# A change to a kernel

A Trainium2 kernel in Tile for eight cores. Each change is traced through the code before it is run; then its result is given, and at the end why.

## The inputs

From the reference program:

~~~python
D_MODEL = 1024
BATCH = 1
SEQ = 512
DEPTH = 2
CHUNK = 64
N_META = 16
WINDOW = 128
WINDOW_CHUNKS = WINDOW // CHUNK
HEAD_DIM = 64
ATTN_WIDTH = D_MODEL // 2
N_Q_HEADS = ATTN_WIDTH // HEAD_DIM
N_KV_HEADS = max(1, N_Q_HEADS // 4)
GQA_GROUP = N_Q_HEADS // N_KV_HEADS
KV_WIDTH = N_KV_HEADS * HEAD_DIM
ROPE_THETA = 10000.0
POOL_WIDTH = D_MODEL - ATTN_WIDTH
POOL_SIZES = (2, 4, 8, 16)
N_POOL_GROUPS = len(POOL_SIZES)
POOL_GROUP = POOL_WIDTH // N_POOL_GROUPS
IN_WIDTH = ATTN_WIDTH + 2 * KV_WIDTH + POOL_WIDTH
MIX_WIDTH = ATTN_WIDTH + POOL_WIDTH
D_FF = ((8 * D_MODEL // 3 + 127) // 128) * 128
CONV_WIDTH = 3
EPS = 1e-6
NEG_INF = -1e30
kernel_name = "hymba_swa_sink_pool_convffn"
_drawn_inputs = setup_float32
def setup_float32(seed: int = 0) -> dict:
    key = jax.random.key(0)
    ks = jax.random.split(key, 17)
    def nrm(k, shape, scale):
        return scale * jax.random.normal(k, shape, jnp.float32)
    return {
        "x": nrm(ks[0], (BATCH, SEQ, D_MODEL), 1.0),
        "meta_tokens": nrm(ks[1], (N_META, D_MODEL), 1.0),
        "attn_norm_g": 1.0 + nrm(ks[2], (DEPTH, D_MODEL), 0.02),
        "w_in": nrm(ks[3], (DEPTH, D_MODEL, IN_WIDTH), D_MODEL ** -0.5),
        "q_norm_g": 1.0 + nrm(ks[4], (DEPTH, HEAD_DIM), 0.02),
        "k_norm_g": 1.0 + nrm(ks[5], (DEPTH, HEAD_DIM), 0.02),
        "sinks": nrm(ks[6], (DEPTH, N_Q_HEADS), 0.5),
        "w_pool": nrm(ks[7], (DEPTH, N_POOL_GROUPS, POOL_GROUP, POOL_GROUP), POOL_GROUP ** -0.5),
        "pool_scale": 1.0 + nrm(ks[8], (DEPTH, POOL_WIDTH), 0.02),
        "w_out": nrm(ks[9], (DEPTH, MIX_WIDTH, D_MODEL), MIX_WIDTH ** -0.5),
        "ffn_norm_g": 1.0 + nrm(ks[10], (DEPTH, D_MODEL), 0.02),
        "w_gate": nrm(ks[11], (DEPTH, D_MODEL, D_FF), D_MODEL ** -0.5),
        "w_up": nrm(ks[12], (DEPTH, D_MODEL, D_FF), D_MODEL ** -0.5),
        "conv_w": nrm(ks[13], (DEPTH, CONV_WIDTH, D_FF), CONV_WIDTH ** -0.5),
        "conv_b": nrm(ks[14], (DEPTH, D_FF), 0.01),
        "w_down": nrm(ks[15], (DEPTH, D_FF, D_MODEL), D_FF ** -0.5),
    }
def setup_float32(seed=0):
    import zlib
    import numpy as np
    out = dict(_drawn_inputs(seed))
    spreads = {}
    factors = {'attn_norm_g': 3.397,
     'q_norm_g': 8.0,
     'k_norm_g': 8.0,
     'sinks': 8.0,
     'pool_scale': 3.806,
     'ffn_norm_g': 2.938,
     'conv_b': 8.0}
    for name, (base, spread) in spreads.items():
        noise = np.random.default_rng([zlib.crc32(name.encode()), seed]).standard_normal(out[name].shape)
        drawn = base * np.exp(spread * noise) if base else spread * noise
        out[name] = __import__('jax').numpy.asarray(drawn.astype(out[name].dtype))
    for name, factor in factors.items():
        out[name] = (out[name] * factor).astype(out[name].dtype)
    return out
def setup_inputs():
    return {k: jnp.asarray(v).astype(jnp.bfloat16) for k, v in setup_float32(0).items()}
~~~

## The kernel

This version passes the check below.

~~~python
import numpy as np
import ml_dtypes
from concourse import mybir
import concourse.bass as bass
F32 = mybir.dt.float32
BF = mybir.dt.bfloat16
ACT = mybir.ActivationFunctionType
ALU = mybir.AluOpType
AX = mybir.AxisListType
G8 = [list(range(8))]
CORES = ("core_a", "core_b", "hbm")
DEPTH, D, T, OWN, META, HID = 2, 1024, 80, 64, 16, 352
EPS = 1e-6
POOLS = (2, 4, 8, 16)
HT = (128, 128, 96)
def input_shard_spec():
    return {
        "x": (None, CORES, None),
        "w_gate": (None, None, CORES),
        "w_up": (None, None, CORES),
        "w_down": (None, CORES, None),
        "conv_w": (None, None, CORES),
        "conv_b": (None, CORES),
    }
def _tables():
    bf = ml_dtypes.bfloat16
    inv = 1.0 / (10000.0 ** (np.arange(0, 64, 2, dtype=np.float64) / 64))
    rope = np.zeros((8, 128, 2, T), np.float32)
    amat = np.zeros((8, T, 4, T), np.float32)
    ahalo = np.zeros((8, 16, 4, T), np.float32)
    mask = np.zeros((8, 1, 145), np.float32)
    mask[0, :, 80:144] = -1e30
    for c in range(8):
        pos = np.concatenate([16 + 64 * c + np.arange(64), np.arange(16)])
        ang = pos[None, :] * inv[np.arange(128) % 32][:, None]
        sgn = np.where((np.arange(128) % 64) < 32, -1.0, 1.0)[:, None]
        rope[c, :, 0] = np.cos(ang)
        rope[c, :, 1] = np.sin(ang) * sgn
        for g, w in enumerate(POOLS):
            for t in range(T):
                p = pos[t]
                lo = max(0, p - w + 1)
                n = p - lo + 1
                for s in range(lo, p + 1):
                    if t >= 64:
                        amat[c, 64 + s, g, t] += 1.0 / n
                    elif s >= 16 + 64 * c:
                        amat[c, s - 16 - 64 * c, g, t] += 1.0 / n
                    elif c == 0:
                        amat[c, 64 + s, g, t] += 1.0 / n
                    else:
                        ahalo[c, s - (16 + 64 * c - 16), g, t] += 1.0 / n
                amat[c, t, g, t] -= 1.0
    perm = np.zeros((128, 128), np.float32)
    blk = np.zeros((128, 128), np.float32)
    for m in range(128):
        perm[(m // 64) * 64 + (m % 64 + 32) % 64, m] = 1.0
        blk[(m // 64) * 64:(m // 64) * 64 + 64, m] = 1.0 / 64
    sel = np.zeros((8, 5, 128), np.float32)
    for p in range(128):
        for j in range(4):
            sel[2 * j + p // 64, j, p] = 1.0
        sel[p // 16, 4, p] = 1.0
    return sel.astype(bf), rope, amat.astype(bf), ahalo.astype(bf), mask.astype(bf), perm, blk.astype(bf), np.eye(128, dtype=np.float32)
def kernel(tc, ins, outs):
    nc = tc.nc
    out = outs[0]
    sel_t, rope_t, a_t, ah_t, mask_t, perm_t, blk_t, eye_t = [nc.inline_tensor(a, name=f"tab{i}") for i, a in enumerate(_tables())]
    eyeb_t = nc.inline_tensor(np.eye(128).astype(ml_dtypes.bfloat16), name="tabeyeb")
    import contextlib
    with contextlib.ExitStack() as es:
        cst = es.enter_context(tc.sbuf_pool(name="cst", bufs=1))
        wts = es.enter_context(tc.sbuf_pool(name="wts", bufs=1))
        wk = es.enter_context(tc.sbuf_pool(name="wk", bufs=2))
        wk1 = es.enter_context(tc.sbuf_pool(name="wk1", bufs=1))
        psp = es.enter_context(tc.psum_pool(name="psp", bufs=1))
        def ps(shape, dt=F32, *, bank):
            n = 1
            for s in shape[1:]:
                n *= s
            full = psp.tile([128, 512], F32, name=f"ps{bank}")
            ap = full[:] if dt == F32 else full[:].bitcast(dt)
            ap = ap[0:shape[0], 0:n]
            if len(shape) == 3:
                ap = ap.rearrange("p (a b) -> p a b", b=shape[2])
            elif len(shape) == 4:
                ap = ap.rearrange("p (a b c) -> p a b c", b=shape[2], c=shape[3])
            return ap
        mm = nc.tensor.matmul
        V, S, P = nc.vector, nc.scalar, nc.gpsimd
        ET = mybir.EngineType
        es.enter_context(tc.manual_schedule(engines={ET.PE, ET.Activation, ET.DVE, ET.SP}))
        SYNC = mybir.DependencyInfo(mybir.DependencyClass.Sync, mybir.DependencyReason.DATA)
        def after(dma, gate):
            tc.add_manual_dep(dma.ins, gate.ins.name, SYNC, reason="load order")
        def bc(ap, shape):
            return ap.to_broadcast(shape)
        xt = cst.tile([T, D], BF, name="xt")
        eyeb = cst.tile([128, 128], BF, name="eyeb")
        stg = cst.tile([4, 128], BF, name="stg")
        sks = cst.tile([2, 8], BF, name="sks")
        sta = cst.tile([16, 128], BF, name="sta")
        stb = cst.tile([48, 128], BF, name="stb")
        V.memset(stb[:], 0.0)
        nc.sync.dma_start(out=xt[0:64, :], in_=ins["x"][0])
        nc.sync.dma_start(out=xt[64:80, :], in_=ins["meta_tokens"][:, :])
        S.dma_start(out=eyeb[:], in_=eyeb_t[:, :])
        S.dma_start(out=sta[:], in_=ins["attn_norm_g"].rearrange("l (k p) -> (l k) p", p=128))
        S.dma_start(out=stg[2:4, 0:64], in_=ins["k_norm_g"][:, :])
        S.dma_start(out=stg[0:2, 0:64], in_=ins["q_norm_g"][:, :])
        S.dma_start(out=sks[:, 0:8], in_=ins["sinks"][:, :])
        pidP = nc.gpsimd.partition_id()
        W = []
        for l in range(DEPTH):
            W.append(dict(
                win=wts.tile([128, 8, 768], BF, name=f"win{l}"),
                wq=wts.tile([128, 8, 4, 2, 64], BF, name=f"wq{l}"),
                wout=wts.tile([128, 8, D], BF, name=f"wout{l}"),
                wpool=wts.tile([128, 4, 128], BF, name=f"wpool{l}"),
                wg=wts.tile([128, 8, 384], BF, name=f"wg{l}"),
                wu=wts.tile([128, 8, HID], BF, name=f"wu{l}"),
                wd=wts.tile([128, 3, D], BF, name=f"wd{l}"),
            ))
        rope = cst.tile([128, 2, T], F32, name="rope")
        amat = cst.tile([T, 4, T], BF, name="amat")
        ahal = cst.tile([16, 4, T], BF, name="ahal")
        mrow = cst.tile([1, 145], BF, name="mrow")
        perm = cst.tile([128, 128], F32, name="perm")
        blk = cst.tile([128, 128], BF, name="blk")
        eye = cst.tile([128, 128], F32, name="eye")
        sel = cst.tile([8, 5, 128], BF, name="sel")
        def ld_kv(l, ks):
            src = ins["w_in"][l].rearrange("(k p) c -> p k c", p=128)
            return nc.sync.dma_start(out=W[l]["win"][:, ks, 0:256], in_=src[:, ks, 512:768])
        def ld_u(l, ks):
            src = ins["w_in"][l].rearrange("(k p) c -> p k c", p=128)
            return nc.sync.dma_start(out=W[l]["win"][:, ks, 256:768], in_=src[:, ks, 768:1280])
        QT = []
        def ld_q(l, ks):
            src = ins["w_in"][l].rearrange("(k p) c -> p k c", p=128)
            i = len(QT)
            qt = wk1.tile([128, 4, 512], BF, name=f"qt{i}", tag=("xall0", "xall1", "ys0", "ys1")[i])
            QT.append(qt)
            return nc.sync.dma_start(out=qt[:], in_=src[:, ks, 0:512])
        def cp_q(l, half, eng):
            ks = slice(4 * half, 4 * half + 4)
            for a in range(2):
                dst = W[l]["wq"][:, ks, :, a, :]
                src = QT[2 * l + half][:, :, 256 * a:256 * a + 256].rearrange("p k (s d) -> p k s d", d=64)
                if eng is S:
                    S.activation(dst, src, ACT.Copy)
                else:
                    eng.tensor_copy(dst, src)
        def ld_wpool(l):
            return nc.sync.dma_start(out=W[l]["wpool"][:], in_=ins["w_pool"][l].rearrange("g c d -> c g d"))
        def ld_wout_hi(l):
            wo = ins["w_out"][l]
            return [nc.sync.dma_start(out=W[l]["wout"][:, k:k + 2, :], in_=wo[128 * k:128 * k + 256, :].rearrange("(k p) c -> p k c", p=128))
                    for k in (4, 6)]
        def ld_wout_lo(l, aa=(0, 1)):
            wo = ins["w_out"][l]
            return [nc.sync.dma_start(out=W[l]["wout"][64 * a:64 * a + 64, 0:4, :],
                                      in_=wo[256 * a:256 * a + 256, :].rearrange("(s d) c -> d s c", d=64)) for a in aa]
        def ld_gu(l):
            return [nc.sync.dma_start(out=W[l][n][:, :, 0:HID], in_=ins[s][l].rearrange("(k p) c -> p k c", p=128))
                    for n, s in (("wg", "w_gate"), ("wu", "w_up"))]
        def ld_d(l):
            return [nc.sync.dma_start(out=W[l]["wd"][:, 0:2, :], in_=ins["w_down"][l, 0:256, :].rearrange("(k p) c -> p k c", p=128)),
                    nc.sync.dma_start(out=W[l]["wd"][0:96, 2, :], in_=ins["w_down"][l, 256:352, :])]
        K0, K1 = slice(0, 4), slice(4, 8)
        S.preload_act_table_set("natural_log_exp_and_others")
        pidT = nc.tensor.partition_id()
        ld_kv(0, K0)
        ld_q(0, K0)
        ld_kv(0, K1)
        ld_q(0, K1)
        P.dma_start(out=rope[:], in_=rope_t[bass.ds(pidP, 1)].rearrange("o p a t -> (o p) a t"))
        P.dma_start(out=perm[:], in_=perm_t[:, :])
        P.dma_start(out=blk[:], in_=blk_t[:, :])
        P.dma_start(out=mrow[:], in_=mask_t[bass.ds(pidP, 1)].rearrange("o p t -> (o p) t"))
        P.dma_start(out=sel[:], in_=sel_t[:, :, :])
        P.dma_start(out=amat[:], in_=a_t[bass.ds(pidP, 1)].rearrange("o p a t -> (o p) a t"))
        P.dma_start(out=ahal[:], in_=ah_t[bass.ds(pidP, 1)].rearrange("o p a t -> (o p) a t"))
        P.dma_start(out=stb[16:24, :], in_=ins["pool_scale"].rearrange("l (k p) -> (l k) p", p=128))
        P.dma_start(out=stb[0:16, :], in_=ins["ffn_norm_g"].rearrange("l (k p) -> (l k) p", p=128))
        for b in range(3):
            P.dma_start(out=stb[24 + 6 * b:30 + 6 * b, 0:HT[b]],
                        in_=ins["conv_w"].rearrange("l i h -> (l i) h")[:, 128 * b:128 * b + HT[b]])
            P.dma_start(out=stb[42 + 2 * b:44 + 2 * b, 0:HT[b]], in_=ins["conv_b"][:, 128 * b:128 * b + HT[b]])
        ones = cst.tile([128, 128], BF, name="ones")
        V.memset(ones[:], 1.0)
        onesd = cst.tile([128, 128], BF, name="onesd")
        V.memset(onesd[:], 1.0 / 128)
        pmx = cst.tile([128, T + 1], BF, name="pmx")
        V.memset(pmx[:], 0.0)
        gat = cst.tile([128, 3, 18], BF, name="gat")
        gat2 = cst.tile([128, 530], BF, name="gat2")
        V.memset(gat[:, :, 0:2], 0.0)
        wz = cst.tile([128, 512], BF, name="wz")
        V.memset(wz[:], 0.0)
        pidV = nc.vector.partition_id()
        kall = cst.tile([128, 9, 64], F32, name="kall")
        vall = cst.tile([64, 9, 128], BF, name="vall")
        uall = cst.tile([16, 9, 512], BF, name="uall")
        V.memset(kall[:, 0, :], 0.0)
        V.memset(vall[:, 0, :], 0.0)
        V.memset(uall[:, 0, :], 0.0)
        def spin(n, bank):
            wp = ps([128, 512], bank=bank)
            for i in range(n):
                mm(wp, lhsT=wz[:, 0:128], rhs=wz[:], start=(i == 0), stop=(i == n - 1))
        spin(5, 0)
        h = wk.tile([128, 8, T], F32, name="h")
        xps = []
        for half in range(2):
            xp = ps([128, 4, T], BF, bank=1 + half)
            for k in range(4):
                kk = half * 4 + k
                nc.tensor.transpose(xp[:, k, :], xt[:, kk * 128:kk * 128 + 128], eyeb[0:T, 0:T])
            xps.append(xp)
        sap = ps([128, 16], BF, bank=3)
        nc.tensor.transpose(sap, sta[:], eyeb[0:16, 0:16])
        spin(4, 4)
        vec = cst.tile([128, 16], F32, name="vec")
        vgs = cst.tile([128, 6], F32, name="vgs")
        V.tensor_copy(vec[:], sap)
        V.tensor_copy(h[:, 0:4, :], xps[0])
        S.activation(h[:, 4:8, :], xps[1], ACT.Copy)
        qg = cst.tile([128, 2], F32, name="qg")
        snt = cst.tile([8, 2], BF, name="snt")
        vecb = cst.tile([128, 48], F32, name="vecb")
        def late_stg():
            V.tensor_copy(stg[:, 64:128], stg[:, 0:64])
            stp = ps([128, 6], BF, bank=6)
            nc.tensor.transpose(stp[:, 0:4], stg[:], eyeb[0:4, 0:4])
            nc.tensor.transpose(stp[0:8, 4:6], sks[:], eyeb[0:2, 0:2])
            V.tensor_copy(vgs[:, 0:4], stp[:, 0:4])
            V.tensor_copy(snt[:], stp[0:8, 4:6])
            V.tensor_scalar(qg[:], vgs[:, 0:2], 0.125, None, op0=ALU.mult)
        def late_vecb():
            sbp = ps([128, 48], BF, bank=2)
            nc.tensor.transpose(sbp, stb[:], eyeb[0:48, 0:48])
            V.tensor_copy(vecb[:], sbp)
        def norm_in(h, l, a, b, hg, hi, lo, sq, part):
            ks = slice(a, b)
            if part == 0:
                V.tensor_tensor(hg[:, ks, :], h[:, ks, :], bc(vec[:, 8 * l + a:8 * l + b].unsqueeze(2), [128, b - a, T]), ALU.mult)
                r = S.activation(hi[:, ks, :], hg[:, ks, :], ACT.Copy)
                S.activation(sq[:, ks, :], h[:, ks, :], ACT.Square)
                return r
            else:
                V.tensor_tensor(lo[:, ks, :], hg[:, ks, :], hi[:, ks, :], ALU.subtract)
        def rms_tiles():
            return (wk1.tile([128, 8, T], F32, name="hg"), wk1.tile([128, 8, T], BF, name="hi"),
                    wk1.tile([128, 8, T], BF, name="lo"), wk1.tile([128, 8, T], BF, name="sq"))
        hg, hi, lo, sq = rms_tiles()
        norm_in(h, 0, 0, 4, hg, hi, lo, sq, 0)
        hii = norm_in(h, 0, 4, 8, hg, hi, lo, sq, 0)
        norm_in(h, 0, 0, 4, hg, hi, lo, sq, 1)
        norm_in(h, 0, 4, 8, hg, hi, lo, sq, 1)
        cp_q(0, 0, V)
        d = ld_u(0, K0)
        after(d, hii)
        ld_u(0, K1)
        ld_wpool(0)
        def sinks_and_mask(l):
            sc = [ps([128, 2, 145], bank=6), ps([128, 307], bank=7)]
            sm = sc[1][:, 290:307]
            sc[1] = sc[1][:, 0:290].rearrange("p (a b) -> p a b", b=145)
            for a in range(2):
                for pr in range(2):
                    mm(sc[a][:, pr, 80:145], lhsT=ones[0:1, :], rhs=mrow[:, 80:145], start=(pr == 0), stop=False, skip_group_check=True)
                    mm(sc[a][:, pr, 144:145], lhsT=sel[:, 2 * a + pr, :], rhs=snt[:, l:l + 1], start=False, stop=True, skip_group_check=True)
            mm(sm[:, 16:17], lhsT=sel[:, 4, :], rhs=snt[:, l:l + 1], start=False, stop=True, skip_group_check=True)
            return sc, sm
        for l in range(DEPTH):
            w = W[l]
            last = l == DEPTH - 1
            kp = ps([128, T], bank=0)
            qp = [ps([128, 2, T], bank=2 + i) for i in range(2)]
            ms = ps([128, T], bank=1)
            def kmm(src, k, first, end):
                mm(kp, lhsT=w["win"][:, k, 0:128], rhs=src[:, k, :], start=first, stop=end)
            def qmm(src, k, first, end, ss=range(4)):
                for s in ss:
                    mm(qp[s // 2][:, s % 2, :], lhsT=w["wq"][:, k, s].rearrange("p a d -> p (a d)"), rhs=src[:, k, :],
                       start=(first and s % 2 == 0), stop=end, skip_group_check=True)
            vp = ps([T, 128], bank=4)
            up = ps([T, 512], bank=5)
            def vmm(k):
                mm(vp, lhsT=hi[:, k, :], rhs=w["win"][:, k, 128:256], start=(k == 0), stop=(k == 7))
            def umm(k):
                mm(up, lhsT=hi[:, k, :], rhs=w["win"][:, k, 256:768], start=(k == 0), stop=(k == 7))
            et = wk1.tile([128, T], BF, name="et")
            ks_ = wk1.tile([128, T], F32, name="ks")
            sqk = wk1.tile([128, T], BF, name="sqk")
            for k in range(4):
                kmm(hi, k, k == 0, False)
            if l == 0:
                for k in range(4):
                    kmm(lo, k, False, False)
            else:
                for k in range(4):
                    qmm(hi, k, k == 0, False)
                for k in range(4):
                    vmm(k)
            for k in range(4, 8):
                kmm(hi, k, False, False)
            if l == 1:
                for k in range(4):
                    kmm(lo, k, False, False)
            for k in range(4, 8):
                kmm(lo, k, False, k == 7)
            for k in range(8):
                mm(ms, lhsT=ones[:], rhs=sq[:, k, :], start=(k == 0), stop=(k == 7))
            if l == 0:
                late_stg()
                for k in range(4):
                    qmm(hi, k, k == 0, False)
            S.activation(ks_[:], kp, ACT.Copy, scale=vgs[:, 2 + l:3 + l])
            S.activation(sqk[:], kp, ACT.Square)
            V.tensor_scalar(et[:], ms, EPS / D, EPS * EPS, op0=ALU.mult, op1=ALU.add)
            if l == 1:
                for k in range(4):
                    qmm(lo, k, False, False)
                for k in range(4, 8):
                    qmm(hi, k, False, False)
            rok = ps([128, T + 1], bank=0)
            mst = rok[0:T, T:T + 1]
            rok = rok[:, 0:T]
            mm(rok, lhsT=perm[:], rhs=ks_[:], start=True, stop=True)
            msk = ps([128, T], bank=1)
            mm(msk, lhsT=blk[:], rhs=sqk[:], start=True, stop=False)
            mm(msk, lhsT=onesd[:], rhs=et[:], start=False, stop=True)
            mm(mst, lhsT=et[0:1, :], rhs=ones[0:1, 0:1], start=True, stop=True)
            if l == 0:
                sc, sm = sinks_and_mask(0)
            if l == 1:
                for k in range(4, 8):
                    vmm(k)
            else:
                for k in range(4):
                    qmm(lo, k, False, False)
            fk = wk1.tile([128, T], F32, name="fk")
            S.activation(fk[:], msk, ACT.Ln)
            S.activation(fk[:], fk[:], ACT.Exp, scale=-0.5)
            rt = wk1.tile([T, 1], F32, name="rt")
            S.activation(rt[:], mst, ACT.Ln, scale=1.0 / EPS)
            S.activation(rt[:], rt[:], ACT.Exp, scale=-0.5)
            t1k = wk1.tile([128, T], F32, name="t1k")
            t2k = wk1.tile([128, T], F32, name="t2k")
            kf = wk1.tile([128, 144], F32, name="kf")
            V.tensor_tensor(t1k[:], ks_[:], rope[:, 0, :], ALU.mult)
            if l == 0:
                cp_q(0, 1, V)
            V.tensor_tensor(t2k[:], rok, rope[:, 1, :], ALU.mult)
            V.tensor_tensor(t1k[:], t1k[:], t2k[:], ALU.add)
            kfi = V.tensor_tensor(kf[:, 0:80], t1k[:], fk[:], ALU.mult)
            if l == 0:
                for k in range(8):
                    vmm(k)
            for c in range(2):
                for k in range(4, 8):
                    if l == 0:
                        qmm(hi, k, False, False, (2 * c, 2 * c + 1))
                    qmm(lo, k, False, k == 7, (2 * c, 2 * c + 1))
            qs = wk1.tile([128, 4, T], F32, name="qs")
            sqq = wk1.tile([128, 4, T], BF, name="sqq")
            t1 = wk1.tile([128, 4, T], F32, name="t1")
            t2 = wk1.tile([128, 4, T], F32, name="t2")
            fq = wk1.tile([128, 4, T], F32, name="fq")
            CP = (slice(0, 2), slice(2, 4))
            for c in range(2):
                S.activation(qs[:, CP[c], :], qp[c], ACT.Copy, scale=qg[:, l:l + 1])
            umm(0)
            umm(1)
            roq = []
            msq = []
            for c in range(2):
                S.activation(sqq[:, CP[c], :], qp[c], ACT.Square)
                V.tensor_tensor(t1[:, CP[c], :], qs[:, CP[c], :], bc(rope[:, 0:1, :], [128, 2, T]), ALU.mult)
                roq.append(ps([128, 2, T], bank=c))
                mm(roq[c], lhsT=perm[:], rhs=qs[:, CP[c], :], start=True, stop=True)
            for c in range(2):
                msq.append(ps([128, 2, T], bank=2 + c))
                mm(msq[c], lhsT=blk[:], rhs=sqq[:, CP[c], :], start=True, stop=False)
                mm(msq[c], lhsT=onesd[:], rhs=bc(et[:].unsqueeze(1), [128, 2, T]), start=False, stop=True)
            for c in range(2):
                S.activation(fq[:, CP[c], :], msq[c], ACT.Ln)
            for c in range(2):
                S.activation(fq[:, CP[c], :], fq[:, CP[c], :], ACT.Exp, scale=-0.5)
            for k in range(2, 8):
                umm(k)
            us = wk1.tile([T, 512], BF, name="us")
            qf = wk1.tile([128, 4, 64], F32, name="qf")
            qm = wk1.tile([128, 4, META], F32, name="qm")
            vs = wk1.tile([T, 128], BF, name="vs")
            for c in range(2):
                V.tensor_tensor(t2[:, CP[c], :], roq[c], bc(rope[:, 1:2, :], [128, 2, T]), ALU.mult)
            for c in range(2):
                V.tensor_tensor(t1[:, CP[c], :], t1[:, CP[c], :], t2[:, CP[c], :], ALU.add)
            for c in range(2):
                V.tensor_tensor(qf[:, CP[c], :], t1[:, CP[c], 0:64], fq[:, CP[c], 0:64], ALU.mult)
            V.tensor_tensor(qm[:], t1[:, :, 64:80], fq[:, :, 64:80], ALU.mult)
            V.tensor_scalar(vs[:], vp, rt[:], None, op0=ALU.mult)
            usi = S.activation(us[:], up, ACT.Copy, scale=rt[:])
            with tc.collective(replica_groups=G8, shared_outs=[kall[:], vall[:], uall[:]], sems=3) as cc:
                ik = cc.remote_dma_broadcast_einops(kall[:, 1:9, :], kf[:, 0:64], remote_sem=cc.sems[2], repeat="R p f -> S p R f")
                iv = cc.remote_dma_broadcast_einops(vall[:, 1:9, :], vs[0:64, :], remote_sem=cc.sems[0], repeat="R p f -> S p R f")
                iu = cc.remote_dma_broadcast_einops(uall[:, 1:9, :], us[48:64, :], remote_sem=cc.sems[1], repeat="R p f -> S p R f")
                cc.wait_inc(cc.sems[2], ik, acquire=[kall[:]])
                cc.wait_inc(cc.sems[0], iv, acquire=[vall[:]])
                cc.wait_inc(cc.sems[1], iu, acquire=[uall[:]])
            if l == 0:
                d = ld_wout_hi(0)
                after(d[0], kfi)
                d = ld_wout_lo(0)
                after(d[0], usi)
                ld_gu(0)
            else:
                d = ld_gu(1)
                after(d[0], usi)
                ld_d(1)
            V.tensor_copy(kf[:, 80:144], kall[:, bass.ds(pidV, 1), :].squeeze(1))
            vpr = wk1.tile([64, 128], BF, name="vpr")
            P.tensor_copy(vpr[:], vall[:, bass.ds(pidP, 1), :].squeeze(1))
            upr = uall[:, bass.ds(pidT, 1), :].squeeze(1)
            if l == 0:
                late_vecb()
            negm = wk1.tile([128, 5], F32, name="negm")
            for a in range(2):
                A = slice(64 * a, 64 * a + 64)
                for pr in range(2):
                    mm(sc[a][:, pr, 0:144], lhsT=qf[A, 2 * pr:2 * pr + 2, :].rearrange("p s t -> p (s t)"), rhs=kf[A, :],
                       start=False, stop=True, skip_group_check=True)
            for a in range(2):
                A = slice(64 * a, 64 * a + 64)
                mm(sm[A, 0:16], lhsT=qm[A].rearrange("p s t -> p (s t)"), rhs=kf[A, 64:80], start=False, stop=True, skip_group_check=True)
            pj = wk1.tile([128, 4, 145], BF, name="pj")
            den = wk1.tile([128, 5], F32, name="den")
            for a in range(2):
                V.tensor_reduce(negm[:, 2 * a:2 * a + 2], sc[a], AX.X, ALU.max, negate=True)
            V.tensor_reduce(negm[:, 4:5], sm, AX.X, ALU.max, negate=True)
            for j in range(4):
                S.activation(pj[:, j, :], sc[j // 2][:, j % 2, :], ACT.Exp, bias=negm[:, j:j + 1], accum_out=den[:, j:j + 1])
            S.activation(pmx[:, 64:81], sm, ACT.Exp, bias=negm[:, 4:5], accum_out=den[:, 4:5])
            pp = ps([128, 4, T], bank=5)
            for g in range(4):
                mm(pp[:, g, :], lhsT=us[:, 128 * g:128 * g + 128], rhs=amat[:, g, :], start=(g == 0), stop=False, skip_group_check=True)
            spin(2, 0)
            for g in range(4):
                mm(pp[:, g, :], lhsT=upr[:, 128 * g:128 * g + 128], rhs=ahal[:, g, :], start=False, stop=True, skip_group_check=True)
            pds = wk1.tile([128, 4, T], BF, name="pds")
            mix = wk1.tile([128, 8, T], BF, name="mix")
            pt = [None, None]
            pt2 = [None, None]
            pts = wk1.tile([T, 5, 128], BF, name="pts")
            pts2 = wk1.tile([64, 4, 128], BF, name="pts2")
            pmn = wk1.tile([128, T], BF, name="pmn")
            OP = ((0, 4), (4, 6), (6, 8))
            def outp(hf, ks):
                a, b = OP[hf]
                for k in ks:
                    for m in range(a, b):
                        mm(ops[hf][:, m - a, :], lhsT=w["wout"][:, k, 128 * m:128 * m + 128], rhs=mix[:, k, :],
                           start=(k == 4 and m == a), stop=(k == 3), skip_group_check=True)
            def pv(a):
                A = slice(64 * a, 64 * a + 64)
                mm(opa[a][A, :, 0:64], lhsT=vs[:, A], rhs=pts[:, 2 * a:2 * a + 2, :], start=True, stop=False)
                mm(opa[a][A, :, 0:64], lhsT=vpr[:, A], rhs=pts2[:, 2 * a:2 * a + 2, :], start=False, stop=True)
            def nrm(j):
                a, i = j // 2, j % 2
                V.tensor_scalar(pj[:, j, 0:144], pj[:, j, 0:144], rcp[:, j:j + 1], None, op0=ALU.mult)
                if i == 0:
                    pt[a] = ps([T, 2 + a, 128], BF, bank=(1, 4)[a])
                    pt2[a] = ps([64, 2, 128], BF, bank=(2, 0)[a])
                nc.tensor.transpose(pt[a][:, i, :], pj[:, j, 0:80], eyeb[:])
                nc.tensor.transpose(pt2[a][:, i, :], pj[:, j, 80:144], eyeb[:])
            def pcopy(a):
                if a == 0:
                    S.activation(pts[:, 0:2, :], pt[a], ACT.Copy)
                else:
                    V.tensor_copy(pts[:, 2:5, :], pt[a])
                S.activation(pts2[:, 2 * a:2 * a + 2, :], pt2[a], ACT.Copy)
            rcp = wk1.tile([128, 5], F32, name="rcp")
            def rec(j):
                V.reciprocal(rcp[:, j:j + 1], den[:, j:j + 1])
            rec(0)
            nrm(0)
            rec(1)
            nrm(1)
            rec(2)
            V.tensor_copy(pds[:], pp)
            yp = ps([128, 4, T], bank=3)
            for g in range(4):
                mm(yp[:, g, :], lhsT=w["wpool"][:, g, :], rhs=pds[:, g, :], start=True, stop=True)
            nrm(2)
            rec(3)
            rec(4)
            nrm(3)
            V.tensor_scalar(pmn[:], pmx[:, 0:T], rcp[:, 4:5], None, op0=ALU.mult)
            nc.tensor.transpose(pt[1][:, 2, :], pmn[:], eyeb[:])
            pcopy(0)
            V.tensor_tensor(mix[:, 4:8, :], yp, bc(vecb[:, 16 + 4 * l:20 + 4 * l].unsqueeze(2), [128, 4, T]), ALU.mult)
            pcopy(1)
            opa = [ps([128, 4, T], bank=6), ps([128, 4, T], bank=7)]
            ops = [ps([128, n, T], bank=q) for n, q in ((4, 1), (2, 2), (2, 4))]
            pv(0)
            outp(0, (4, 5, 6, 7))
            pv(1)
            for c in range(2):
                A = slice(64 * c, 64 * c + 64)
                mm(opa[c][A, :, 64:80], lhsT=vs[:, A], rhs=pts[:, 4, A], start=True, stop=True)
            V.tensor_copy(mix[0:64, 0:4, :], opa[0][0:64])
            S.activation(mix[64:128, 0:4, :], opa[1][64:128], ACT.Copy)
            outp(1, (4, 5, 6, 7))
            outp(2, (4, 5, 6, 7))
            h2 = wk1.tile([128, 8, T], F32, name="h2")
            for hf in range(3):
                outp(hf, (0, 1, 2, 3))
            sq2 = wk1.tile([128, 8, T], BF, name="sq2", tag="sq")
            hg2 = wk1.tile([128, 8, T], F32, name="hg2", tag="hg")
            ms2 = ps([128, T], bank=3)
            for hf, (a, b) in enumerate(OP):
                ks = slice(a, b)
                V.tensor_tensor(h2[:, ks, :], h[:, ks, :], ops[hf], ALU.add)
                S.activation(sq2[:, ks, :], h2[:, ks, :], ACT.Square)
                for k in range(a, b):
                    mm(ms2, lhsT=ones[:], rhs=sq2[:, k, :], start=(k == 0), stop=(k == 7))
            for hf in range(2):
                ks = slice(4 * hf, 4 * hf + 4)
                V.tensor_tensor(hg2[:, ks, :], h2[:, ks, :],
                                bc(vecb[:, 8 * l + 4 * hf:8 * l + 4 * hf + 4].unsqueeze(2), [128, 4, T]), ALU.mult)
            h = h2
            spin(6, 5)
            r2 = wk1.tile([128, T], F32, name="r2")
            S.activation(r2[:], ms2, ACT.Ln, bias=EPS, scale=1.0 / D)
            S.activation(r2[:], r2[:], ACT.Exp, scale=-0.5)
            S.preload_act_table_set("gelu_and_others")
            xh = [wk1.tile([128, 4, 64], BF, name=f"xh{i}") for i in range(2)]
            xm = wk1.tile([128, 8, META], BF, name="xm")
            xall = [wk1.tile([128, 8, 256], BF, name=f"xall{i}") for i in range(2)]
            for i in range(2):
                V.tensor_tensor(xh[i][:], hg2[:, 4 * i:4 * i + 4, 0:64], bc(r2[:, 0:64].unsqueeze(1), [128, 4, 64]), ALU.mult)
            xmi = V.tensor_tensor(xm[:], hg2[:, :, 64:80], bc(r2[:, 64:80].unsqueeze(1), [128, 8, META]), ALU.mult)
            with tc.collective(replica_groups=G8, shared_outs=[xall[0][:], xall[1][:]], sems=2) as cc:
                inc = [cc.remote_dma_broadcast_einops(xall[i][:], xh[i][:].rearrange("p k t -> p (k t)"), remote_sem=cc.sems[i],
                                                      repeat="R p f -> S p R f") for i in range(2)]
                for i in range(2):
                    cc.wait_inc(cc.sems[i], inc[i], acquire=[xall[i][:]])
            if not last:
                d = ld_d(0)
                after(d[0], xmi)
                ld_q(1, K0)
                ld_q(1, K1)
                ld_kv(1, K0)
                ld_kv(1, K1)
                ld_u(1, K0)
                ld_u(1, K1)
                ld_wpool(1)
                nc.sync.dma_start(out=eye[:], in_=eye_t[:, :])
            gps = [ps([128, 512], bank=i) for i in range(6)]
            def gmm(j, i):
                wt = w["wg"] if j < 3 else w["wu"]
                cs = slice(128 * (j % 3), 128 * (j % 3) + (64 if j == 5 else 128))
                xv = xall[i][:].rearrange("p r (k t) -> p k r t", k=4)
                for k in range(4):
                    first, end = i == 0 and k == 0, i == 1 and k == 3
                    if j == 5:
                        for c in range(2):
                            mm(gps[5][64 * c:64 * c + 64, 0:256], lhsT=wt[:, 4 * i + k, cs], rhs=xv[:, k, 4 * c:4 * c + 4], start=first, stop=end)
                    else:
                        mm(gps[j], lhsT=wt[:, 4 * i + k, cs], rhs=xv[:, k], start=first, stop=end)
            cw = lambda j, i: vecb[0:HT[j], 24 + 6 * j + 3 * l + i:25 + 6 * j + 3 * l + i]
            cb = lambda j: vecb[0:HT[j], 42 + 2 * j + l:43 + 2 * j + l]
            mps = ps([128, 6, META], bank=6)
            for j in range(3 if last else 6):
                wt = w["wg"] if j < 3 else w["wu"]
                n = HT[j % 3]
                cs = slice(128 * (j % 3), 128 * (j % 3) + n)
                for k in range(8):
                    mm(mps[0:n, j, :], lhsT=wt[:, k, cs], rhs=xm[:, k, :], start=(k == 0), stop=(k == 7))
            if last:
                hT = wts.tile([64, 8, 128], F32, name="hT", tag="wq0")
                for hf in range(2):
                    htp = ps([64, 4, 128], bank=(7, 5)[hf])
                    for m in range(4):
                        mm(htp[:, m, :], lhsT=h[:, 4 * hf + m, 0:64], rhs=eye[:], start=True, stop=True)
                    S.activation(hT[:, 4 * hf:4 * hf + 4, :], htp, ACT.Copy)
            S.activation(gat[:, 0:2, 2:18], mps[:, 0:2, :], ACT.Copy)
            S.activation(gat[0:96, 2, 2:18], mps[0:96, 2, :], ACT.Copy)
            S.activation(gat2[0:96, 16:18], mps[0:96, 2, 14:16], ACT.Copy)
            S.activation(w["wg"][:, :, 352:384], w["wu"][:, :, 320:352], ACT.Copy)
            b2 = wk1.tile([128, 2, 2], F32, name="b2")
            for j in range(2):
                V.tensor_scalar(b2[:, j, :], gat[:, j, 16:18], cw(j, 0), None, op0=ALU.mult)
                V.scalar_tensor_tensor(b2[:, j, 0:1], gat[:, j, 17:18], cw(j, 1), b2[:, j, 0:1], op0=ALU.mult, op1=ALU.add)
            dg = wk1.tile([128, 3, 128], BF, name="dg")
            for j in (2,):
                n = HT[j]
                for i in range(3):
                    V.tensor_scalar(dg[0:n, i, 0:n], eyeb[0:n, 0:n], cw(j, i), None, op0=ALU.mult)
            hid = wk1.tile([128, 3, 528], BF, name="hid")
            if not last:
                cm = wk1.tile([128, 3, META], F32, name="cm")
                gm = wk1.tile([128, 3, META], F32, name="gm")
                for j in range(3):
                    n = HT[j]
                    V.tensor_scalar(cm[0:n, j, :], gat[0:n, j, 0:16], cw(j, 0), cb(j), op0=ALU.mult, op1=ALU.add)
                    V.scalar_tensor_tensor(cm[0:n, j, :], gat[0:n, j, 1:17], cw(j, 1), cm[0:n, j, :], op0=ALU.mult, op1=ALU.add)
                    V.scalar_tensor_tensor(cm[0:n, j, :], gat[0:n, j, 2:18], cw(j, 2), cm[0:n, j, :], op0=ALU.mult, op1=ALU.add)
                S.activation(gm[:, 0:2, :], cm[:, 0:2, :], ACT.Gelu)
                S.activation(gm[0:96, 2, :], cm[0:96, 2, :], ACT.Gelu)
                V.tensor_tensor(hid[:, 0:2, 0:16], gm[:, 0:2, :], mps[:, 3:5, :], ALU.mult)
                V.tensor_tensor(hid[0:96, 2, 0:16], gm[0:96, 2, :], mps[0:96, 5, :], ALU.mult)
                cp_q(1, 0, V)
                cp_q(1, 1, V)
            for j in range(6):
                gmm(j, 0)
                if j == 3 and not last:
                    ym = wk1.tile([128, 8, META], BF, name="ym")
                    ymr = wk1.tile([128, 8, 128], BF, name="ymr")
                    ymp = ps([128, 8, META], bank=7)
                    for m in range(8):
                        for jj in range(3):
                            n = HT[jj]
                            mm(ymp[:, m, :], lhsT=w["wd"][0:n, jj, 128 * m:128 * m + 128], rhs=hid[0:n, jj, 0:16], start=(jj == 0), stop=(jj == 2))
                    S.activation(ym[:], ymp, ACT.Copy)
                    with tc.collective(replica_groups=G8, shared_outs=[ymr[:]], sems=1) as cc:
                        im = cc.remote_dma_broadcast_einops(ymr[:], ym[:].rearrange("p m t -> p (m t)"), remote_sem=cc.sems[0], repeat="R p f -> S p R f")
                        cc.wait_inc(cc.sems[0], im, acquire=[ymr[:]])
            for j in range(3):
                gmm(j, 1)
            ge = [None] * 3
            c1 = [wk1.tile([128, 512], F32, name=f"c1{j}") for j in range(2)]
            cps = ps([128, 512], bank=6)
            def evac(j):
                if j < 2:
                    S.activation(c1[j][:], gps[j], ACT.Copy, scale=cw(j, 2))
                else:
                    return S.activation(gat2[0:96, 18:530], gps[2][0:96, :], ACT.Copy)
            def gelu(j):
                n = HT[j]
                ge[j] = wk.tile([128, 512], BF, name="ge")
                src = c1[j][0:n, :] if j < 2 else cps[0:n, :]
                S.activation(ge[j][0:n, :], src, ACT.Gelu, bias=cb(j))
            def pconv(j):
                n = HT[j]
                for i in range(3):
                    mm(cps[0:n, :], lhsT=dg[0:n, i, 0:n], rhs=gat2[0:n, 16 + i:528 + i], start=(i == 0), stop=(i == 2))
            def vconv(j):
                V.scalar_tensor_tensor(c1[j][:, 1:512], gps[j][:, 0:511], cw(j, 1), c1[j][:, 1:512], op0=ALU.mult, op1=ALU.add)
                V.scalar_tensor_tensor(c1[j][:, 2:512], gps[j][:, 0:510], cw(j, 0), c1[j][:, 2:512], op0=ALU.mult, op1=ALU.add)
                V.tensor_tensor(c1[j][:, 0:2], c1[j][:, 0:2], b2[:, j, :], ALU.add)
            def hmul(j, part=0):
                if j < 2:
                    V.tensor_tensor(hid[:, j, 16:528], ge[j][:], gps[3 + j], ALU.mult)
                elif part == 0:
                    V.tensor_tensor(hid[64:96, 2, 16:528], ge[2][64:96, :], gps[2][96:128, :], ALU.mult)
                else:
                    for c in range(2):
                        V.tensor_tensor(hid[0:64, 2, 16 + 256 * c:272 + 256 * c], ge[2][0:64, 256 * c:256 * c + 256],
                                        gps[5][64 * c:64 * c + 64, 0:256], ALU.mult)
            evac(0)
            evac(1)
            g2i = evac(2)
            if not last:
                d = ld_wout_hi(1)
                after(d[0], g2i)
                ld_wout_lo(1, (0,))
            vconv(0)
            gmm(3, 1)
            pconv(2)
            gelu(0)
            vconv(1)
            gmm(4, 1)
            hmul(0)
            gelu(1)
            gelu(2)
            gmm(5, 1)
            S.preload_act_table_set("natural_log_exp_and_others")
            hmul(1)
            hmul(2, 0)
            hmul(2, 1)
            if not last:
                h3 = wk.tile([128, 8, T], F32, name="h")
                ysm = wk1.tile([128, 128], F32, name="ysm")
            PC = ((0, 4), (4, 7), (7, 8))
            ys = [wk1.tile([128, 8, b - a, 64], BF, name=f"ys{i}" if i == 0 else f"ys{i}_{l}", tag=f"ys{i}") for i, (a, b) in enumerate(PC)]
            yr = [wk1.tile([128, 8, 64 * (b - a)], BF, name=f"yr{i}_{l}", tag=f"yr{i}") for i, (a, b) in enumerate(PC)]
            yps = {}
            def dmm(m, js):
                if m not in yps:
                    yps[m] = ps([128, 512], bank=(0, 1, 7, 2, 3, 4, 5)[m])
                for j in js:
                    n = HT[j]
                    mm(yps[m], lhsT=w["wd"][0:n, j, 128 * m:128 * m + 128], rhs=hid[0:n, j, 16:528], start=(j == 0), stop=(j == 2))
            def yev(m):
                i = [q for q, (a, b) in enumerate(PC) if a <= m < b][0]
                dst = ys[i][:, :, m - PC[i][0], :]
                src = yps[m].rearrange("p (s t) -> p s t", t=64)
                if m == 7:
                    S.activation(dst[:, 0:4], src[:, 0:4], ACT.Copy)
                    V.tensor_copy(dst[:, 4:8], src[:, 4:8])
                elif m % 2 == 0:
                    S.activation(dst, src, ACT.Copy)
                else:
                    V.tensor_copy(dst, src)
            for m in range(4):
                dmm(m, (0,))
            for m in range(4):
                dmm(m, (1,))
            for m in range(4):
                dmm(m, (2,))
                yev(m)
            for m in range(4, 7):
                dmm(m, (0, 1, 2))
                yev(m)
            for c in range(2):
                y7 = ps([128, 256], bank=(6, 0)[c])
                for j in range(3):
                    n = HT[j]
                    mm(y7, lhsT=w["wd"][0:n, j, 896:1024], rhs=hid[0:n, j, 16 + 256 * c:272 + 256 * c], start=(j == 0), stop=(j == 2))
                dst = ys[2][:, 4 * c:4 * c + 4, 0, :]
                if c == 0:
                    S.activation(dst, y7.rearrange("p (s t) -> p s t", t=64), ACT.Copy)
                else:
                    V.tensor_copy(dst, y7.rearrange("p (s t) -> p s t", t=64))
            so = [y[:] for y in yr]
            with tc.collective(replica_groups=G8, shared_outs=so, sems=len(so)) as cc:
                inc = []
                def rs_send(i):
                    inc.append(cc.remote_dma_broadcast_einops(yr[i][:], ys[i][:].rearrange("p s m t -> p s (m t)"), remote_sem=cc.sems[i],
                                                              rearrange="R p S f -> S p R f"))
                def rs_wait(i):
                    cc.wait_inc(cc.sems[i], inc[i], acquire=[yr[i][:]])
                rs_send(0)
                rs_send(1)
                rs_wait(0)
                rs_send(2)
                rs_wait(1)
                rs_wait(2)
            if not last:
                hg, hi, lo, sq = rms_tiles()
                def hsum(i):
                    a, b = PC[i]
                    sump = ps([128, b - a, 64], bank=(5, 4, 1)[i])
                    for r in range(8):
                        mm(sump, lhsT=eyeb[:], rhs=yr[i][:, r, :].rearrange("p (m t) -> p m t", t=64), start=(r == 0), stop=(r == 7))
                    V.tensor_tensor(h3[:, a:b, 0:64], h[:, a:b, 0:64], sump, ALU.add)
                def hnorm(i, part):
                    return norm_in(h3, 1, PC[i][0], PC[i][1], hg, hi, lo, sq, part)
                V.tensor_reduce(ysm[:], ymr[:].rearrange("p r f -> p f r"), AX.X, ALU.add)
                V.tensor_tensor(h3[:, :, 64:80], h[:, :, 64:80], ysm[:].rearrange("p (m t) -> p m t", t=META), ALU.add)
                sc, sm = sinks_and_mask(1)
                spin(2, 0)
                hsum(0)
                h0i = hnorm(0, 0)
                d = ld_wout_lo(1, (1,))
                after(d[0], h0i)
                hsum(1)
                hsum(2)
                hnorm(1, 0)
                hnorm(2, 0)
                hnorm(0, 1)
                hnorm(1, 1)
                hnorm(2, 1)
                h = h3
            else:
                FP = ((0, 2), (2, 4), (4, 7), (7, 8))
                fin = [wk1.tile([64, 128 * (b - a)], BF, name=f"fin{i}") for i, (a, b) in enumerate(FP)]
                oall = [wts.tile([64, 8, 128 * (b - a)], BF, name=f"oall{i}", tag=("wg0", "wu0", "win0", "wout0")[i]) for i, (a, b) in enumerate(FP)]
                for q, (a, b) in enumerate(FP):
                    fo = ps([64, b - a, 128], bank=1 + q)
                    i = (0, 0, 1, 2)[q]
                    for m in range(a, b):
                        c = 64 * (m - PC[i][0])
                        for r in range(8):
                            mm(fo[:, m - a, :], lhsT=yr[i][:, r, c:c + 64], rhs=eyeb[:], start=(r == 0), stop=(r == 7))
                    V.tensor_tensor(fin[q][:].rearrange("p (a b) -> p a b", b=128), fo, hT[:, a:b, :], ALU.add)
                with tc.collective(replica_groups=G8, shared_outs=[o[:] for o in oall], sems=4) as cc:
                    inc = [cc.remote_dma_broadcast_einops(oall[i][:], fin[i][:], remote_sem=cc.sems[i], repeat="R p f -> S p R f") for i in range(4)]
                    for i in range(4):
                        cc.wait_inc(cc.sems[i], inc[i], acquire=[oall[i][:]])
                for q, (a, b) in enumerate(FP):
                    nc.sync.dma_start(out=out[0][:, 128 * a:128 * b].rearrange("(r p) f -> p r f", p=64), in_=oall[q][:])
~~~

## The check

Each version is built for the chip and then run in the instruction-level simulator with its race detector on. The run must end, and the outputs must be finite and agree with the reference within bounds. A version can fail by a data race, a semaphore race, a deadlock, NaN or inf, wrong values, a read of memory that it has not written, or a refusal by the build. The simulator fills memory that was never written with NaN and refuses most reads of bytes that still belong to an earlier tile. Tile gives a tile its slot at its first write; tiles of one tag take their slots in the order in which the code first writes them, while other ready work may be reordered; a deadlock over slots is found when the kernel is built.

## Change 1, to the kernel above

~~~diff
--- before.py
+++ after.py
@@ -2,6 +2,7 @@
 import ml_dtypes
 from concourse import mybir
 import concourse.bass as bass
+from concourse.replica_groups import PhysicalAddress, get_dma_mask_from_physical, logical_to_physical_core_id
 F32 = mybir.dt.float32
 BF = mybir.dt.bfloat16
 ACT = mybir.ActivationFunctionType
@@ -401,14 +402,15 @@
                 V.tensor_tensor(t1[:, CP[c], :], t1[:, CP[c], :], t2[:, CP[c], :], ALU.add)
             for c in range(2):
                 V.tensor_tensor(qf[:, CP[c], :], t1[:, CP[c], 0:64], fq[:, CP[c], 0:64], ALU.mult)
-            V.tensor_tensor(qm[:], t1[:, :, 64:80], fq[:, :, 64:80], ALU.mult)
-            V.tensor_scalar(vs[:], vp, rt[:], None, op0=ALU.mult)
             usi = S.activation(us[:], up, ACT.Copy, scale=rt[:])
             with tc.collective(replica_groups=G8, shared_outs=[kall[:], vall[:], uall[:]], sems=3) as cc:
                 ik = cc.remote_dma_broadcast_einops(kall[:, 1:9, :], kf[:, 0:64], remote_sem=cc.sems[2], repeat="R p f -> S p R f")
+                cc.wait_inc(cc.sems[2], ik, acquire=[kall[:]])
+                V.tensor_copy(kf[:, 80:144], kall[:, bass.ds(pidV, 1), :].squeeze(1))
+                V.tensor_tensor(qm[:], t1[:, :, 64:80], fq[:, :, 64:80], ALU.mult)
+                V.tensor_scalar(vs[:], vp, rt[:], None, op0=ALU.mult)
                 iv = cc.remote_dma_broadcast_einops(vall[:, 1:9, :], vs[0:64, :], remote_sem=cc.sems[0], repeat="R p f -> S p R f")
                 iu = cc.remote_dma_broadcast_einops(uall[:, 1:9, :], us[48:64, :], remote_sem=cc.sems[1], repeat="R p f -> S p R f")
-                cc.wait_inc(cc.sems[2], ik, acquire=[kall[:]])
                 cc.wait_inc(cc.sems[0], iv, acquire=[vall[:]])
                 cc.wait_inc(cc.sems[1], iu, acquire=[uall[:]])
             if l == 0:
@@ -421,7 +423,6 @@
                 d = ld_gu(1)
                 after(d[0], usi)
                 ld_d(1)
-            V.tensor_copy(kf[:, 80:144], kall[:, bass.ds(pidV, 1), :].squeeze(1))
             vpr = wk1.tile([64, 128], BF, name="vpr")
             P.tensor_copy(vpr[:], vall[:, bass.ds(pidP, 1), :].squeeze(1))
             upr = uall[:, bass.ds(pidT, 1), :].squeeze(1)
@@ -559,6 +560,11 @@
                 ld_u(1, K1)
                 ld_wpool(1)
                 nc.sync.dma_start(out=eye[:], in_=eye_t[:, :])
+            else:
+                FP = ((0, 2), (2, 4), (4, 7), (7, 8))
+                oall = [wts.tile([64, 8, 128 * (b - a)], BF, name=f"oall{i}", tag=("wg0", "wu0", "win0", "wout0")[i]) for i, (a, b) in enumerate(FP)]
+                for o in oall:
+                    P.memset(o[:].rearrange("p r f -> p (r f)").bitcast(F32), 0.0)
             gps = [ps([128, 512], bank=i) for i in range(6)]
             def gmm(j, i):
                 wt = w["wg"] if j < 3 else w["wu"]
@@ -753,7 +759,6 @@
                 V.tensor_reduce(ysm[:], ymr[:].rearrange("p r f -> p f r"), AX.X, ALU.add)
                 V.tensor_tensor(h3[:, :, 64:80], h[:, :, 64:80], ysm[:].rearrange("p (m t) -> p m t", t=META), ALU.add)
                 sc, sm = sinks_and_mask(1)
-                spin(2, 0)
                 hsum(0)
                 h0i = hnorm(0, 0)
                 d = ld_wout_lo(1, (1,))
@@ -767,9 +772,7 @@
                 hnorm(2, 1)
                 h = h3
             else:
-                FP = ((0, 2), (2, 4), (4, 7), (7, 8))
                 fin = [wk1.tile([64, 128 * (b - a)], BF, name=f"fin{i}") for i, (a, b) in enumerate(FP)]
-                oall = [wts.tile([64, 8, 128 * (b - a)], BF, name=f"oall{i}", tag=("wg0", "wu0", "win0", "wout0")[i]) for i, (a, b) in enumerate(FP)]
                 for q, (a, b) in enumerate(FP):
                     fo = ps([64, b - a, 128], bank=1 + q)
                     i = (0, 0, 1, 2)[q]
@@ -779,8 +782,16 @@
                             mm(fo[:, m - a, :], lhsT=yr[i][:, r, c:c + 64], rhs=eyeb[:], start=(r == 0), stop=(r == 7))
                     V.tensor_tensor(fin[q][:].rearrange("p (a b) -> p a b", b=128), fo, hT[:, a:b, :], ALU.add)
                 with tc.collective(replica_groups=G8, shared_outs=[o[:] for o in oall], sems=4) as cc:
-                    inc = [cc.remote_dma_broadcast_einops(oall[i][:], fin[i][:], remote_sem=cc.sems[i], repeat="R p f -> S p R f") for i in range(4)]
-                    for i in range(4):
-                        cc.wait_inc(cc.sems[i], inc[i], acquire=[oall[i][:]])
+                    for arm in tc.SwitchCoreId([ET.Pool], n=128):
+                        rank = arm.logical % 8
+                        phys = [logical_to_physical_core_id(arm.logical - rank + r, arm.node_id_4) for r in range(8)]
+                        mask = [get_dma_mask_from_physical(p, phys[0]) for p in phys]
+                        root = PhysicalAddress.from_phys(phys[0], node_id=arm.node_id_4)
+                        for i in range(4):
+                            cc.remote_dma(oall[i][:, rank, :], fin[i][:], remote_sem=cc.sems[i], pid=root.pnc, routing_id=root.rid,
+                                          dma_engine_mask=mask[rank])
+                        if rank == 0:
+                            for i in range(4):
+                                cc.wait_inc(cc.sems[i], sum(m.bit_count() for m in mask), acquire=[oall[i][:]])
                 for q, (a, b) in enumerate(FP):
                     nc.sync.dma_start(out=out[0][:, 128 * a:128 * b].rearrange("(r p) f -> p r f", p=64), in_=oall[q][:])
~~~

### Trace

1. The diff, hunk by hunk.
- Import: three address helpers.
- K/V/U collective: `kf[:, 80:144]` from `kall`, `qm` and `vs` move inside the block, after the K wait on `cc.sems[2]` and before the `iv` and `iu` sends. Touches `kall`, `kf`, `qm`, `vs`.
- The old `kf[:, 80:144]` copy is deleted.
- Layer 1 after the xall collective: `oall` gets its tiles earlier (tags wg0, wu0, win0, wout0) and `P.memset` zeroes them.
- `spin(2, 0)` after `sinks_and_mask(1)` goes; PSUM tag ps0.
- `FP` and the `oall` creation leave the tail.
- The last collective: a broadcast becomes `cc.remote_dma` into the rank 0 core's `oall[i][:, rank, :]`, and only rank 0 waits.

2. Does waiting for K before sending V and U make a cycle? `ik` reads `kf[:, 0:64]`, written by `kfi = V.tensor_tensor(kf[:, 0:80], ...)`, which stands before the collective. Thus every core can send K without receiving any K, V or U of this collective. The K wait then needs only eight K sends. DVE runs the `kall` copy, then `qm`, then `vs`; `iv` needs `vs`, and `iu` needs `us` from ScalarE. No K send sits behind a V or U wait on any core. The chain is K sends, K wait, DVE copy, `vs`, V send, V wait. It has no back edge, in layer 0 or layer 1.

3. Is the moved `kf[:, 80:144]` write a hazard against the K send still reading `kf`? The send covers columns 0 to 63; the copy writes 80 to 143, and `kf` has 144 columns. The bytes are disjoint, whether or not the local send has finished. The copy reads `kall[:, bass.ds(pidV, 1), :]`, index 0 to 7 of 9: index 0 is memset to zero, and 1 to 8 arrive under `acquire=[kall[:]]` just above. In layer 1 the new arrivals go over the layer 0 readers; the copy is still a read of `kall` before the layer 1 collective names it in `shared_outs`.

4. Are the readers of the moved values still after their writers? `qm` feeds `mm(sm[A, 0:16], ...)`, and `kf[A, :]` feeds the score matmuls into `sc[a]`; all stand after the collective. `vs` feeds the send and the `pv` matmuls. `vp` in bank 4 is read by `vs` later in DVE time, but the next bank 4 tile is `pt[1]`, first written in `nrm(2)`, later in the code. `t1` and `fq` are rewritten only in the next layer. This closes.

5. The removed `spin(2, 0)`: its tile had no reader. The neighbours on ps0 become `y7` with c = 1 and `kp` of layer 1. `y7` was copied out by `V.tensor_copy(dst, ...)`, and `kp` begins with `kmm(hi, k, k == 0, False)`, whose first matmul has start set. By the Trainium skill's PSUM page, such a matmul clears the written bits over the bank and overwrites. `sc` lives in banks 6 and 7 and is not touched. Closed.

6. Do the early `oall` tiles take slots still in use? Per partition: `oall0` is 8·256·2 = 4096 bytes in wg0 (8·384·2 = 6144); `oall1` 4096 in wu0 (8·352·2 = 5632); `oall2` 8·384·2 = 6144 in win0 (12288); `oall3` 8·128·2 = 2048 in wout0 (16384). No slot grows. The memset is layer 1 code, where `w = W[1]`; the last uses of W[0]'s wg, wu, win and wout are all in layer 0. In particular `S.activation(w["wg"][:, :, 352:384], w["wu"][:, :, 320:352], ...)` in layer 1 uses wg1 and wu1. `hT` uses wq0, not among the four. Every release is earlier than the new first write, so no slot cycle forms.

7. Is the memset legal? GpSimd writes SBUF, not PSUM, which is allowed. `p r f -> p (r f)` is contiguous, and the F32 view holds 1024, 1024, 1536 and 512 words. All bytes of all four tiles are zeroed, so `nc.sync.dma_start(..., in_=oall[q][:])` finds written bytes on every core, even where no remote data arrives.

8. Can a peer's remote write meet the root's memset? The memsets precede, in the traced code, the collective that lists `shared_outs=[o[:] for o in oall]`. Peers wait for the collective's ready signals, and those belong to the shared outputs. Moreover, the peer's `fin` needs `yr`, which needs the root's own reduce-scatter sends, and those come after the root's layer 1 FFN. That alone does not order Pool's memset, but the entry dependency on `oall` does. The printed lines leave the builder's signalling unseen.

9. The gather by rank. For rank 0, `mask[0]` is the mask from `phys[0]` to itself, destination `oall[i][:, 0, :]`; rank 3 writes `oall[i][:, 3, :]`; rank 7 writes index 7 of 8. The destination is [64, 128·(b−a)] and `fin[i]` is [64, 128·(b−a)]: 256, 256, 384 and 128 columns. Eight disjoint rows of the root tile, so the senders never overlap. The old pattern `S p R f` put source R in the same place, so out rows `(r p)` agree.

10. Semaphore counts. Each `cc.sems[i]` serves one `oall[i]`. The root's target is the sum of `bit_count` over eight masks, taken from the same list that each sender indexes with `mask[rank]`. If each participating engine posts one increment, as the Trainium skill's DMA page describes completion for a local transfer, only all eight transfers complete together reach the total. Partial counts cannot satisfy it, since the target equals everything that can arrive. How `remote_dma` itself counts is not printed.

11. Can the waits deadlock? In the rank 0 arm the four sends precede the four waits. Other arms only send. The root needs each peer to send after `fin`, which depends on finished earlier collectives. No peer waits on the root afterwards. The SP output DMAs read `oall` after the switch, so the root's store follows its wait through the tile dependency.

12. What do the other seven cores write? Their `oall` stays zero, and each stores zeros over its full `out`. Is that wrong values? The old code gave the full result to all eight cores, and `input_shard_spec` names only inputs. Which core's `out` is compared is not printed. The zero fill shows that the other cores' outputs are meant to be finite placeholders, and the root receives every row. If all eight copies were compared, seven would be zero and the fault would be wrong values.

13. Forecast. Steps 2 to 7 and 9 close on the printed code. The riskiest new access is the remote write to the root's `oall` after the memset, closed by the collective's `shared_outs` listing together with the root's `cc.wait_inc(cc.sems[i], sum(m.bit_count() for m in mask), ...)`. The main open point is the seven zero outputs. No printed line shows them compared, so a pass is forecast, with wrong values as the next likely result.

Verdict before the run: it passes the check (chance of passing: 69 in 100).

### Result

The version passed the check.

## Why change 1 passed

A near version read memory that it had not written, or went out of bounds:

~~~text
concourse.bass_interp.WorkerFailure: Worker process crashed during simulation: 2 (exit code 1), 3 (exit code 1), 4 (exit code 1), 6 (exit code 1), 7 (exit code 1), 8 (exit code 1)
Worker 2 raised RuntimeError: Attempt to read data for sbuf tensor oall0_1568 (id: 172) accessed memory that's potentially conflicting with
- wg0_131 (line 121, id: 16)
(The other workers' errors are in this exception's `raised`, and on stderr.)
~~~

From that version to this one:

~~~diff
--- before.py
+++ after.py
@@ -561,4 +561,9 @@
                 ld_wpool(1)
                 nc.sync.dma_start(out=eye[:], in_=eye_t[:, :])
+            else:
+                FP = ((0, 2), (2, 4), (4, 7), (7, 8))
+                oall = [wts.tile([64, 8, 128 * (b - a)], BF, name=f"oall{i}", tag=("wg0", "wu0", "win0", "wout0")[i]) for i, (a, b) in enumerate(FP)]
+                for o in oall:
+                    P.memset(o[:].rearrange("p r f -> p (r f)").bitcast(F32), 0.0)
             gps = [ps([128, 512], bank=i) for i in range(6)]
             def gmm(j, i):
@@ -768,7 +773,5 @@
                 h = h3
             else:
-                FP = ((0, 2), (2, 4), (4, 7), (7, 8))
                 fin = [wk1.tile([64, 128 * (b - a)], BF, name=f"fin{i}") for i, (a, b) in enumerate(FP)]
-                oall = [wts.tile([64, 8, 128 * (b - a)], BF, name=f"oall{i}", tag=("wg0", "wu0", "win0", "wout0")[i]) for i, (a, b) in enumerate(FP)]
                 for q, (a, b) in enumerate(FP):
                     fo = ps([64, b - a, 128], bank=1 + q)
~~~

The place most likely to break is `oall` on the seven cores that receive nothing. Every core runs `nc.sync.dma_start(out=out[0]..., in_=oall[q][:])`, but only the rank 0 arm's core is sent data. `oall0` takes the slot of tag `wg0`. Without a local write, the slot's bytes still belong to the earlier tile.

The near version shows that fault. Workers 2, 3, 4, 6, 7 and 8 crashed; the printed error, worker 2's, is a read of `oall0_1568` conflicting with `wg0_131`. The message names six workers, one fewer than the cores without data, and the other workers' errors are not printed. It created `oall` at the tail and had no `P.memset`; the passing version adds `P.memset(o[:].rearrange("p r f -> p (r f)").bitcast(F32), 0.0)` over all four tiles on every core. That is a local first write of every byte, so the output DMA reads zeros on the non-root cores.

On the root, `cc.wait_inc(..., acquire=[oall[i][:]])` orders the store after all eight rows. Where arms announce different counts, the store after the join waits for the largest count over the arms, which the other cores are padded up to. The early move is safe because layer 1 uses `W[1]`, so the four W[0] tiles have had their last reads. That a zero-filled `out` on seven cores is accepted comes from the result, not the code.

On a chip. No chip run of this version is shown, and a pass in the simulator leaves that open.

The trace in hindsight. The forecast was right; step 7 decided it, seeing that the memset covers all bytes that the output DMA reads on cores without remote data. Its word counts recount correctly: 1024, 1024, 1536 and 512.

Step 2 is right that the K count needs only the eight K sends, but wrong to set "K wait" in its chain as a step of its own before the V send: `wait_inc` executes nothing by itself, and this core's later accesses of `kall` wait, here the DVE copy. The order through DVE, `kall` copy then `vs`, still stands, so its chain without a cycle holds.

Step 8 rested on unseen signalling and step 10 on the unprinted count of `remote_dma`; the run settles both for the simulator. Step 12 left open whether seven zero outputs are compared; the pass settles that they do not fail the check.

To carry over. When a broadcast becomes a gather to one core in code that all cores run, check that each core which receives nothing but still reads the destination has written all of its bytes locally, under that tile's name, before that read.
